# A change to a kernel

A Trainium2 kernel in raw Bass. Each change is traced through the code before it is run; then its result is given, and at the end why.

## The inputs

From the reference program:

~~~python
D_MODEL = 1024
BATCH = 1
SEQ = 128
DEPTH = 2
DEC_BATCH = 1
DEC_SEQ = 512
PAST_LEN = 128
GRID_W = 64
ATTN_WIDTH = 512
N_HEADS = 8
N_KV_HEADS = 2
HEAD_DIM = 64
GQA = N_HEADS // N_KV_HEADS
ROPE_THETA = 10000.0
ROT_PAIRS = HEAD_DIM // 4
Q_BLOCK = 128
SSM_WIDTH = 512
SSM_HEADS = 8
SSM_HEAD_DIM = 64
SSM_GROUPS = 2
SSM_STATE = 64
CONV_W = 5
CHUNK = 128
N_EXPERTS = 16
EC_FACTOR = 2
EXPERT_FF = 1024
EPS = 1e-6
MIX_WIDTH = ATTN_WIDTH + SSM_WIDTH
Q_DIM = N_HEADS * HEAD_DIM
KV_DIM = N_KV_HEADS * HEAD_DIM
BC_DIM = SSM_GROUPS * SSM_STATE
CONV_DIM = SSM_WIDTH + 2 * BC_DIM
IN_DIM = Q_DIM + 2 * KV_DIM + CONV_DIM + SSM_WIDTH + 2 * SSM_HEADS
SPLITS = (Q_DIM, Q_DIM + KV_DIM, Q_DIM + 2 * KV_DIM, Q_DIM + 2 * KV_DIM + CONV_DIM,
          Q_DIM + 2 * KV_DIM + CONV_DIM + SSM_WIDTH)
kernel_name = "hybrid_attn_ssd_ec_diffusion_step"
~~~

The reference program's inputs, by name, type and shape:

~~~text
x_prompt: float32 [1, 128, 1024]
x_sample: float32 [1, 512, 1024]
cache_k: float32 [1, 2, 128, 2, 64]
cache_v: float32 [1, 2, 128, 2, 64]
state_ssm: float32 [1, 2, 2, 8, 64, 64]
c: float32 [1, 1024]
c_ctx: float32 [1024]
norm1: float32 [2, 1024]
norm2: float32 [2, 1024]
ada_w: float32 [2, 1024, 6144]
ada_b: float32 [2, 6144]
w_in: float32 [2, 1024, 2064]
conv_w: float32 [2, 5, 768]
conv_b: float32 [2, 768]
q_norm: float32 [2, 64]
k_norm: float32 [2, 64]
A_log: float32 [2, 2, 8]
dt_bias: float32 [2, 2, 8]
d_skip: float32 [2, 8]
ssm_norm: float32 [2, 512]
w_out: float32 [2, 1024, 1024]
w_router: float32 [2, 1024, 16]
w_gate: float32 [2, 16, 1024, 1024]
w_up: float32 [2, 16, 1024, 1024]
w_down: float32 [2, 16, 1024, 1024]
~~~

## The kernel

This version passes the check below. Parts that the changes do not touch are left out, as marked.

~~~python
from contextlib import ExitStack
import numpy as np
import concourse.bass as bass
from concourse import mybir
F32 = mybir.dt.float32
F32R = mybir.dt.float32r
I32 = mybir.dt.int32
U32 = mybir.dt.uint32
ALU = mybir.AluOpType
ACT = mybir.ActivationFunctionType
AX = mybir.AxisListType
P = 128
D = 1024
KD = D // P
LAYERS = 2
CTX, LAT = 128, 512
TOK = CTX + LAT
NT = TOK // P
HD = 64
HEADS, KVH = 8, 2
GQ = HEADS // KVH
# ... lines 22 to 28 left out
EXP = 16
CAP_L, CAP_C = 64, 16
SLOT = CAP_L + CAP_C
GRP = 32
# ... lines 33 to 35 left out
PAD = 3 * GRP
MAIN = 768
REST = 256
# ... lines 39 to 45 left out
CL = CW + LAT
# ... lines 47 to 50 left out
def build(nc, x_prompt, x_sample, cache_k, cache_v, state, vrows, bparams, rope, ada_first, ada_rest, w_in, w_out,
          w_router, w_exp, x_res, new_k, new_v, new_h):
    ctx = ExitStack()
    with ctx:
# ... lines 55 to 58 left out
        RA = sb("RA", [P, NT * D])
        ident = sb("ident", [P, P])
# ... lines 61 to 94 left out
        idx_g = sb("idx_g", [SLOT, 1], I32)
# ... lines 96 to 106 left out
        RC = tb("RC", [P, NT * D])
# ... lines 108 to 111 left out
        xe = sb("xe", [P, KD, PAD])
        hdT = sb("hdT", [P, KD, PAD])
        ada1 = sb("ada1", [P, KD, 2 * D])
        PS = ctx.enter_context(nc.psum_tensor("PS", [P, 8 * 512], F32))
        def bank(b, n=512):
            return PS[:, b * 512:b * 512 + n]
        x_t = RA[:, :].rearrange("p (t d) -> p t d", t=NT)
# ... lines 119 to 129 left out
        g1b = RE[:, 0:2 * D].rearrange("p (s d) -> p s d", s=2)
        junk = RE[:, 2 * D:3 * D]
        optmp = RF[:, 0:D]
        halves = RA[:, :].rearrange("p (t c) -> p t c", t=NT)
# ... lines 134 to 138 left out
        qtmp = [a.rearrange("p (h d) -> p h d", h=HEADS) for a in (RA[:, 4096:4352], RA[:, 4352:4608], RE[:, 3200:3456], RE[:, 3456:3712])]
# ... lines 140 to 149 left out
        Gm = [halves[:, 2 + i, 0:512].rearrange("p (r g c) -> p r g c", r=2, g=2) for i in range(2)]
        xskip = arena[:, 5120:6144].rearrange("p (r c) -> p r c", r=2)
        ytmp2 = arena[:, W_Q:W_Q + 1024].rearrange("p (r c) -> p r c", r=2)
        xw = [arena[:, 4096 + 1024 * i:5120 + 1024 * i] for i in range(4)]
# ... lines 154 to 160 stand in the diff
        wb = RE[0:HROW + EXP, HALF:2 * HALF]
        topv = RE[0:HROW + EXP, 2 * HALF:2 * HALF + CAP_L]
        mrg = RE[0:EXP, 2 * HALF + CAP_L:2 * HALF + 4 * CAP_L].rearrange("p (i c) -> p i c", i=3)
        lgT = RF[:, 0:TOK]
        xs_early = [arena[:, t * D:(t + 1) * D] for t in range(4)] + [arena[:, W_Q:W_Q + D]]
        oneh = arena[0:SLOT, W_Q + D:W_Q + D + TOK]
        junk0 = arena[:, W_Q + 2 * D:W_Q + 3 * D]
        primes = []
        class Signal:
            def __init__(self, name, per, unit=1, primed=False):
                self.sem = ctx.enter_context(nc.semaphore(name))
                self.per, self.unit = per, unit
                self.one = int(primed)
                if primed:
                    primes.append(self.sem)
            def at(self, l, n):
                return l * (self.per * self.unit) + (n * self.unit + self.one)
        class Chain:
# ... lines 179 to 183 left out
            def link(self, ins):
                self.n += 1
                ins.then_inc(self.sem, 1)
# ... lines 187 to 193 left out
        vec_in = Signal("vec_in", 2, 16)
# ... lines 195 to 208 left out
        vec_ps = Signal("vec_ps", 1)
# ... lines 210 to 311 left out
        idx_rdy = Signal("idx_rdy", EXP + 2)
        idxs_rdy = Signal("idxs_rdy", EXP)
        held = Signal("held", 2 * EXP + 1, primed=True)
# ... lines 315 to 327 stand in the diff
        g2_rdy = Signal("g2_rdy", 1)
        TG_PS, TG_DVE, TG_ACT = (0, 10, 15), (0, 5, 8), (0, 5, 7)
        def unit(u):
# ... lines 331 to 335 left out
        xT_view = PS[:, 3072:4096].rearrange("p (b c) -> p b c", b=2)[:, :, 0:4 * SLOT].rearrange("p b (j s) -> p b j s", s=SLOT)
# ... lines 337 to 341 left out
        def place(n):
# ... lines 343 to 346 left out
        def _(sp):
# ... lines 348 to 370 left out
            for l in range(LAYERS):
# ... lines 372 to 381 left out
                if l:
                    sp.wait_ge(landed.sem, landed.at(l, 0) - 1)
                    sp.dma_start(arena[:, 0:4 * D].rearrange("p (t d) -> p t d", d=D), x_res[0:4 * P, :].rearrange("(t p) d -> p t d", p=P)
# ... lines 385 to 389 left out
                if l:
                    sp.wait_ge(dn_used.sem, dn_used.at(l, 0))
# ... lines 392 to 422 left out
                def down_parts(E):
                    for j in range(2):
                        sp.wait_ge(dn_used.sem, 2 * E + j)
# ... lines 426 to 475 left out
        def _(pe):
            mm = nc.tensor.matmul
            def vectors_turned(l):
                pe.wait_ge(vec_in.sem, vec_in.at(l, 2))
                nc.tensor.transpose(bank(0, VROWS), vr[0:VROWS, :], ident[0:VROWS, 0:VROWS]).then_inc(vec_ps.sem, 1)
            def first_modulation(l, chunks):
                for c in chunks:
                    if c % 2 == 0:
                        pe.wait_ge(ada_in[c // 2].sem, ada_in[c // 2].at(l, 1))
                    for q in range(4):
                        last = mm(PS[32 * q:32 * q + 2, 512:1024], silc[:, c, :], ada1[:, c, q * 512:(q + 1) * 512],
                                  start=(c == 0), stop=(c == KD - 1), skip_group_check=True)
                if c == KD - 1:
                    last.then_inc(ada_used.sem, 1)
            def first_rows(l):
# ... lines 491 to 493 left out
                for i in range(4):
                    last = nc.tensor.transpose(PS[:, 512 + i * P:512 + (i + 1) * P], mrows[:, i * P:(i + 1) * P], ident[:, :])
                last.then_inc(mod_ps.sem, 1)
            def last_rows_spread(l):
                pe.wait_ge(oh_rdy.sem, oh_rdy.at(l - 1, 1))
                for t in range(NT):
                    if t >= 3:
                        pe.wait_ge(x_add.sem, x_add.at(l - 1, t - 2))
                    for h in range(2):
                        o = last_rows(t) + 512 * h
                        last = mm(PS[:, o:o + 512], oneh[:, t * P:(t + 1) * P], ys[:, h * 512:(h + 1) * 512], start=True, stop=True)
# ... lines 505 to 507 left out
            def transpose_groups(l, groups):
                for g in groups:
# ... lines 510 to 512 left out
                    for i in range(4):
                        t, j = (0, 4 * g + i) if g < 2 else (1 + i, g - 2)
                        if i == 0 and g in (0, 2):
                            pe.wait_ge(xn_rdy.sem, xn_rdy.at(l, NT if g else 1))
                        src = xs_early[t] if l else x_t[:, t, :]
                        last = nc.tensor.transpose(bank(group_bank(l, g))[:, i * P:(i + 1) * P], src[:, j * P:(j + 1) * P], ident[:, :])
                    last.then_inc(tg_ps.sem, 1)
# ... lines 520 to 528 stand in the diff
                last.then_inc(xT_ps.sem, 1)
            def gate_up(l, e, E):
                pe.wait_ge(xe_rdy.sem, l * (EXP + 1) + (e + 1))
                for k in range(KD):
# ... lines 533 to 551 stand in the diff
                for k in range(KD):
                    if k % 4 == 0:
                        pe.wait_ge(ew_in[4 + k // 4].sem, E * 16 + 16)
                    w = down_weights(k)
                    flags = dict(stop=(k == KD - 1), skip_group_check=True)
                    first = k == 0
                    tok = lambda grp: hdT[:, k, GRP * grp:GRP * (grp + 1)]
                    for q in range(3):
                        mm(PS[GRP * q:GRP * (q + 1), 1536:2048], tok(q), w[:, 0:512], start=first, **flags)
                    for grp in range(2):
                        mm(PS[96:P, 1536 + grp * REST:1536 + (grp + 1) * REST], tok(grp), w[:, MAIN:D],
                           start=first and grp == 0, **flags)
                    for q in range(3):
                        mm(PS[GRP * q:GRP * (q + 1), 2048:2304], tok(q), w[:, 512:MAIN], start=first, **flags)
                    last = mm(PS[96:P, 2048:2304], tok(2), w[:, MAIN:D], start=first, **flags)
                    if k % 4 == 3:
                        last.then_inc(dn_used.sem, 1)
            pe.wait_ge(dve_consts, 4)
            pe.wait_ge(pool_consts, 5)
            for l in range(LAYERS):
# ... lines 572 to 583 left out
                def project(width, lhs, rhs, midway=None):
# ... lines 585 to 589 left out
                    o = place(n) * 512
                    for k in range(KD):
# ... lines 592 to 596 left out
                        last = mm(PS[:, o:o + width], lhs(k), rhs(k), start=(k == 0), stop=(k == KD - 1))
                    last.then_inc(ip_ps.sem, 1)
                    n += 1
                def rest_of_modulation(c):
                    pe.wait_ge(ada2_in[c % 2].sem, ada2_in[c % 2].at(l, c // 2 + 1))
                    for b in range(2):
                        for q in range(4):
                            last = mm(PS[32 * q:32 * q + 2, (6 + b) * 512:(7 + b) * 512], silc[:, c, :],
                                      ada2[:, c % 2, (4 * b + q) * 512:(4 * b + q + 1) * 512],
                                      start=(c == 0), stop=(c == KD - 1), skip_group_check=True)
                    last.then_inc(ada2_used.sem, 1)
                def conv_tokens(t):
# ... lines 609 to 612 left out
                    for c in range(5):
                        last = nc.tensor.transpose(PS[:, 2048 + c * P:2048 + (c + 1) * P], cv[:, c, conv_cols(t)], ident[:, :])
                    last.then_inc(tok_ps.sem, 1)
                def sums():
                    pe.wait_ge(ip_ev.sem, ip_ev.at(l, 17))
                    pe.wait_ge(a_rdy.sem, a_rdy.at(l, 1))
                    mm(PS[:, 1024:1064], upto[:, :], adt[:, :, 0:8], start=True, stop=True)
                    mm(PS[:, 1064:1104], since[:, :], adt[:, :, 8:16], start=True, stop=True)
                    mm(PS[:, 1104:1144], ones[:, :], adt[:, :, 0:8], start=True, stop=True)
                    mm(PS[:, 1144:1184], ones[:, :], adt[:, :, 8:16], start=True, stop=True).then_inc(cs_ps.sem, 1)
# ... lines 623 to 689 left out
                def within_chunk(t):
                    if t:
                        pe.wait_ge(yd_ev.sem, yd_ev.at(l, t))
                    for r in range(2):
                        pe.wait_ge(w_rdy.sem, w_rdy.at(l, 2 * t + r + 1))
                        pe.wait_ge(xdt_rdy.sem, xdt_rdy.at(l, 2 * t + r + 1))
                        for h in range(8):
                            last = mm(PS[:, 2048 + h * HD:2048 + (h + 1) * HD], EW[t % 2][:, r, h * P:(h + 1) * P],
                                      xdt[t % 2][:, r, h * HD:(h + 1) * HD], start=(r == 0 and h == 0), stop=(r == 1),
                                      skip_group_check=True)
# ... lines 700 to 781 left out
                def qk(u):
# ... lines 783 to 785 left out
                    if u == 0:
                        for m in range(GQ):
                            for g in range(KVH):
                                rows = slice(g * HD, (g + 1) * HD)
                                last = mm(PS[:, 3072 + g * 512 + m * P:3072 + g * 512 + (m + 1) * P], qT[rows, 0, m * P:(m + 1) * P], kT[rows, 0:P],
                                          start=True, stop=True)
                    else:
                        for o, n_, k0 in ((0, LAT, 2 * P), (LAT, P, P)):
                            for g in range(KVH):
                                rows = slice(g * HD, (g + 1) * HD)
# ... lines 796 to 859 left out
                for g in range(5):
# ... lines 861 to 865 left out
                    b = bank((4, 5, 6, 2, 3)[g])
                    for i in range(4):
                        t, j = (1 + i, 3 + g) if g else (0, 4 + i)
                        last = nc.tensor.transpose(b[:, i * P:(i + 1) * P], cat[:, t, j * P:(j + 1) * P], ident[:, :])
# ... lines 870 to 873 left out
                def normed_tile(t):
# ... lines 875 to 878 left out
                    for j in range(KD):
                        o = (4 + 2 * (t % 2)) * 512 + j * P
                        last = nc.tensor.transpose(PS[:, o:o + P], x_t[:, t, j * P:(j + 1) * P], ident[:, :])
                    last.then_inc(tg_ps.sem, 1)
                for t in range(NT):
# ... lines 884 to 888 left out
                    for hlf in range(2):
                        for k in range(KD):
                            o = (t % 2) * 1024 + hlf * 512
                            w = KD * IN_DIM + k * D + hlf * 512
                            last = mm(PS[:, o:o + 512], hT[:, k, t * P:(t + 1) * P], arena[:, w:w + 512],
# ... lines 894 to 898 left out
                def router(o, t0, t1):
                    pe.wait_ge(tg_dve.sem, tg_dve.at(l, TG_DVE[2] + t1))
                    pe.wait_ge(tg_act.sem, tg_act.at(l, TG_ACT[2] + t1))
                    for k in range(0, KD, 4):
                        for q in range(4):
                            last = mm(PS[32 * q:32 * q + EXP, o:o + (t1 - t0) * P], wr[:, k + q, :], hT[:, k + q, t0 * P:t1 * P],
                                      start=(k == 0), stop=(k + 4 == KD), skip_group_check=True)
                    return last
                def logits_turned(o, t0, t1):
                    for t in range(t0, t1):
                        last = nc.tensor.transpose(PS[:, o + (t - t0) * P:o + (t - t0 + 1) * P], lgT[:, t * P:(t + 1) * P], ident[:, :])
# ... lines 910 to 921 left out
                for t in range(NT):
                    last = nc.tensor.transpose(PS[0:EXP, t * P:(t + 1) * P], aff[:, t, :], ident[:, :])
                last.then_inc(affT_ps.sem, 1)
                for s in range(2):
                    for j in range(KD):
                        o = 2048 + (s * KD + j) * P
                        last = nc.tensor.transpose(PS[:, o:o + P], mod[:, 40 + j, s:s + 1].to_broadcast([P, P]), ident[:, :])
                last.then_inc(g2_ps.sem, 1)
                pe.wait_ge(top_rdy.sem, top_rdy.at(l, 1))
                for i in range(2):
                    last = nc.tensor.transpose(PS[0:SLOT, 1024 + i * P:1024 + (i + 1) * P], top[:, i, :], ident[:, :])
# ... lines 933 to 951 stand in the diff
                    first_modulation(l + 1, range(4))
                down(l * EXP + EXP - 1)
                if l + 1 < LAYERS:
# ... lines 955 to 957 left out
        def _(act):
# ... lines 959 to 963 left out
            def move_groups(l, amp, shift):
                for g in range(1, 10, 2):
                    act.wait_ge(tg_ps.sem, tg_ps.at(l, g + 1))
                    b = bank(group_bank(l, g))
# ... lines 968 to 973 left out
            def put(out, in_, a, s):
                if a is None:
                    return A(out, in_, ACT.Copy)
                if s is None:
                    return A(out, in_, ACT.Copy, scale=a)
                return A(out, in_, ACT.Identity, scale=a, bias=s)
            def shifted(l, t):
                act.wait_ge(tg_ps.sem, tg_ps.at(l, TG_PS[2] + t + 1))
                for j in range(4, KD):
                    o = (4 + 2 * (t % 2)) * 512 + j * P
                    last = put(hT[:, j, t * P:(t + 1) * P], PS[:, o:o + P], amp2[:, j, min(t, 1):min(t, 1) + 1],
                               mod[:, 24 + j, min(t, 1):min(t, 1) + 1])
# ... lines 986 to 1004 stand in the diff
                    act.dma_start(x_t[:, 1:NT, :], x_sample.rearrange("(t p) d -> p t d", p=P)).then_inc(x_in.sem, 16)
                act.wait_ge(vp_rdy.sem, vp_rdy.at(l, 1))
                if l == 0:
                    A(silc[:, :, :].rearrange("p k s -> p s k"), vp[:, R_C:R_C + 16].rearrange("p (s k) -> p s k", s=2),
                      ACT.Silu).then_inc(silc_rdy.sem, 1)
                def rows_copied():
                    act.wait_ge(ada_used.sem, ada_used.at(l, 1))
                    act.wait_ge(rows0.sem, rows0.at(l, 1))
                    for q in range(4) if l else (0, 1):
                        last = A(mrows[32 * q:32 * q + 2, :], PS[32 * q:32 * q + 2, 512:1024], ACT.Copy)
# ... lines 1015 to 1031 left out
                def evac(out, in_):
                    nonlocal n
                    act.wait_ge(ip_ps.sem, ip_ps.at(l, n + 1))
                    A(out, in_, ACT.Copy).then_inc(ip_ev.sem, 1)
                    n += 1
                def conv_silu(c):
                    act.wait_ge(conv_rdy.sem, conv_rdy.at(l, c + 1))
                    A(cv[:, c, :], cv[:, c, :], ACT.Silu).then_inc(xs_rdy.sem, 1)
                for c in range(NC_):
                    evac(xin[:, c, CW + 2:CW + 2 + LAT], bank(place(n)))
                    evac(xin[:, c, 2:2 + CTX], bank(place(n), CTX))
# ... lines 1043 to 1047 left out
                def keys_evac(t):
                    nonlocal n
                    b = bank(place(n))
                    act.wait_ge(ip_ps.sem, ip_ps.at(l, n + 1))
                    A(kv_t[:, t, :], b[:, 0:256], ACT.Copy)
                    A(dtr[:, t, :], b[:, 256:272], ACT.Copy).then_inc(ip_ev.sem, 1)
                    n += 1
                def queries_evac(t):
                    evac(q_t[:, t, :].rearrange("p (m g d) -> p g m d", m=GQ, g=KVH),
                         bank(place(n)).rearrange("p (g m d) -> p g m d", g=KVH, m=GQ))
                def tokens_evac(t):
                    act.wait_ge(tok_ps.sem, tok_ps.at(l, t + 1))
                    A(tokx[:, t, :], PS[:, 2048:2688], ACT.Copy).then_inc(tok_ev.sem, 1)
# ... lines 1061 to 1072 left out
                def queries_out(t):
                    act.wait_ge(qT_ps.sem, qT_ps.at(l, t + 1))
                    A(qT[:, t, 0:512], bank((5, 1, 2, 3, 1)[t]), ACT.Copy).then_inc(qT_rdy.sem, 1)
# ... lines 1076 to 1110 left out
                for t in range(NT):
                    if t == 0:
                        act.wait_ge(hf_ps.sem, hf_ps.at(l, 1))
                        act.wait_ge(h0_ps.sem, h0_ps.at(l, 1))
                        A(hst[:, :, :, :].rearrange("p r m c -> p (r m c)"), bank(6), ACT.Copy).then_inc(hf_ev.sem, 1)
# ... lines 1116 to 1122 left out
                    A(z_t[:, t, :], bank(place(n)), ACT.Silu).then_inc(ip_ev.sem, 1)
                    n += 1
                    if t == NT - 2:
                        act.wait_ge(kT_ps.sem, kT_ps.at(l, 1))
                        A(kT, PS[:, 1024:1792], ACT.Copy).then_inc(kT_rdy.sem, 1)
# ... lines 1128 to 1136 left out
                def unnormed(n):
# ... lines 1138 to 1140 left out
                    A(o_sb, bank(7), ACT.Copy).then_inc(o_cp.sem, 1)
# ... lines 1142 to 1165 left out
                A(g1b[:, 0, :], PS[:, 0:1024], ACT.Copy)
                A(g1b[:, 1, :], PS[:, 1024:2048], ACT.Copy).then_inc(g1_rdy.sem, 1)
                unnormed(GQ)
                for g in (1, 3):
                    act.wait_ge(tg_ps.sem, tg_ps.at(l, TG_PS[1] + g + 1))
                    A(hT[:, 3 + g, CTX:TOK], bank((4, 5, 6, 2, 3)[g]), ACT.Copy, scale=vp[:, R_SN + g - 1:R_SN + g]).then_inc(tg_act.sem, 1)
# ... lines 1172 to 1183 left out
                A(lgT[:, 0:3 * P], PS[:, 1024:1024 + 3 * P], ACT.Copy).then_inc(lg_cp.sem, 1)
                shifted(l, NT - 1)
                act.wait_ge(lg_ps.sem, lg_ps.at(l, 2))
                A(lgT[:, 3 * P:TOK], PS[:, 1536:1536 + 2 * P], ACT.Copy).then_inc(lg_cp.sem, 1)
# ... lines 1188 to 1190 left out
                act.wait_ge(stored.sem, stored.at(l, 2 * NT))
                A(g2r[0:CAP_L, :], PS[0:CAP_L, 3072:4096], ACT.Copy)
                for st in range(2):
# ... lines 1194 to 1204 stand in the diff
            chain = Chain(dve, "dve_chain", DVE_LINKS)
            first = Chain(dve, "dve_first", DVE_FIRST)
            loop = Chain(dve, "dve_loop", DVE_LOOP)
            link = chain.link
            def also(sig, ins, l, n):
                ins.then_inc(sig.sem, 1)
# ... lines 1211 to 1219 left out
            def move_groups(l, amp, shift):
                for g in range(0, 10, 2):
                    dve.wait_ge(tg_ps.sem, tg_ps.at(l, g + 1))
                    b = bank(group_bank(l, g))
# ... lines 1224 to 1234 left out
                return V.tensor_scalar(out, in_, a, s, ALU.mult, ALU.add)
            def column(ch, l, e, i, out, sig):
                ins = V.tensor_scalar(out, col[:, i, bass.ds(e, 1)] if not isinstance(e, int) else col[:, i, e:e + 1],
# ... lines 1238 to 1262 stand in the diff
                V.tensor_scalar(gcur[:, :].unsqueeze(2), gall[:, :, e:e + 1] if isinstance(e, int) else gall[:, :, bass.ds(e, 1)],
                                1.0, None, ALU.mult).then_inc(idxs_rdy.sem, 1)
                dve.wait_ge(idxs_rdy.sem, E + 1)
                dve.wait_ge(dn_used.sem, 2 * E + 3)
                V.scalar_tensor_tensor(ys[:, 0:MAIN], PS[0:SLOT, 1536:1536 + MAIN], gcur[0:SLOT, 0:1], g2r[:, 0:MAIN],
                                       ALU.mult, ALU.mult)
                for g, n in enumerate((GRP, GRP, CAP_C)):
                    o = 1536 + g * REST
                    ins = V.scalar_tensor_tensor(ys[GRP * g:GRP * g + n, MAIN:D], PS[PAD:PAD + n, o:o + REST], gcur[PAD:PAD + n, g:g + 1],
                                                 g2x[0:n, g // 2, :], ALU.mult, ALU.mult)
                ins.then_inc(ys_rdy.sem, 1)
            def vectors_in(l):
                dve.wait_ge(vec_ps.sem, vec_ps.at(l, 1))
                also(vp_rdy, V.tensor_copy(vp[:, :], bank(0, VROWS)), l, 1)
                V.memset(mrows, 0.0).then_inc(rows0.sem, 1)
            def last_slots(l):
                dve.wait_ge(iota_ps.sem, iota_ps.at(l, 1))
                for t in range(NT):
                    ins = V.tensor_scalar(oneh[:, t * P:(t + 1) * P], PS[0:SLOT, 1024:1024 + P], float(t * P - 1), col[:, 1, EXP - 1:EXP],
                                          ALU.add, ALU.is_equal)
                ins.then_inc(oh_rdy.sem, 1)
# ... lines 1284 to 1293 left out
            for l in range(LAYERS):
# ... lines 1295 to 1297 left out
                def rows_copied():
                    dve.wait_ge(ada_used.sem, ada_used.at(l, 1))
                    dve.wait_ge(rows0.sem, rows0.at(l, 1))
                    for q in (2, 3):
                        ins = V.tensor_copy(mrows[32 * q:32 * q + 2, :], PS[32 * q:32 * q + 2, 512:1024])
                    ins.then_inc(rows_dve.sem, 1)
                def modulation(b, place):
                    src = place.rearrange("p (i q c) -> p q i c", i=4, q=4)[:, :, :, 0:2]
                    return V.tensor_tensor(mod[:, 16 * b:16 * b + 16, :].rearrange("p (q i) s -> p q i s", q=4), src,
                                           vp[:, 16 * b:16 * b + 16].rearrange("p (q i) -> p q i", q=4).unsqueeze(3).broadcast_to([P, 4, 4, 2]), ALU.add)
                def first_rows():
# ... lines 1309 to 1311 left out
                    link(modulation(0, bank(1)))
# ... lines 1313 to 1318 left out
                def added(t):
                    dve.wait_ge(oh_ps.sem, oh_ps.at(l - 1, t + 1))
                    o = last_rows(t)
                    V.tensor_tensor(xs_early[t], PS[:, o:o + D], xs_early[t], ALU.add).then_inc(x_add.sem, 1)
                if l:
# ... lines 1324 to 1326 left out
                    mean_eps(l, 0, 0, D)
# ... lines 1328 to 1345 left out
                for c in range(NC_):
                    dve.wait_ge(tap0.sem, tap0.at(l, c + 1))
                    for w in range(1, CONV_W):
                        r_ = R_CW + w * NC_ + c
                        ins = V.scalar_tensor_tensor(cv[:, c, :], xin[:, c, w:w + CL], vp[:, r_:r_ + 1], cv[:, c, :], ALU.mult, ALU.add)
                        if w < CONV_W - 1:
                            link(ins)
                    ins.then_inc(conv_rdy.sem, 1)
# ... lines 1354 to 1375 left out
                for q in (2, 3):
                    ins = V.tensor_copy(mrows2[32 * q:32 * q + 2, :, :], PS[32 * q:32 * q + 2, 3072:4096].rearrange("p (b c) -> p b c", b=2))
                ins.then_inc(rows_dve2.sem, 1)
# ... lines 1379 to 1382 left out
                for h in range(KVH):
# ... lines 1384 to 1393 left out
                    ins = V.tensor_tensor(hi, ktmp[2], ktmp[3], ALU.add)
                    if h == KVH - 1:
                        ins.then_inc(k_rdy.sem, 1)
# ... lines 1397 to 1405 left out
                for g in range(2):
                    rows = slice(g * HD, (g + 1) * HD)
# ... lines 1408 to 1434 left out
                def masked(t):
                    dve.wait_ge(G_ps.sem, G_ps.at(l, 2 * t + 2))
                    for r in range(2):
                        G2 = bank(5, 256).rearrange("p (g c) -> p g c", g=2)
                        ins = V.tensor_tensor(Gm[t % 2][:, r, :, :], G2, (upto, since)[r][:, :].unsqueeze(1).broadcast_to([P, 2, P]), ALU.mult)
                    also(gm_rdy, ins, l, t + 1)
                def weights(t):
                    for r in range(2):
                        dve.wait_ge(e_rdy.sem, e_rdy.at(l, 2 * t + r + 1))
                        for g in range(2):
                            e_ = EW[t % 2][:, r, g * 512:(g + 1) * 512].rearrange("p (h i) -> p h i", h=GQ)
                            ins = V.tensor_tensor(e_, e_, Gm[t % 2][:, r, g, :].unsqueeze(1).broadcast_to([P, GQ, P]), ALU.mult)
                        ins.then_inc(w_rdy.sem, 1)
                masked(0)
                weights(0)
                for s in range(4):
                    dve.wait_ge(S_ps.sem, S_ps.at(l, s + 1))
                    if s == 0:
                        V.tensor_copy(hctx.rearrange("p r c -> p (r c)"), bank(4)).then_inc(h_rdy.sem, 1)
# ... lines 1454 to 1459 left out
                def tile_out(t):
                    y = cat[:, t, 512:1024]
                    dve.wait_ge(skip_rdy.sem, skip_rdy.at(l, t + 1))
                    if t:
                        dve.wait_ge(y_ps.sem, y_ps.at(l, t))
                        for r in range(2):
                            off = PS[:, 3072:4096].rearrange("p (g r c) -> p g r c", g=2, r=2)[:, :, r, :].rearrange("p g (h c) -> p g h c", c=HD)
                            ins = V.tensor_tensor(ytmp2[:, r, :].rearrange("p (g h c) -> p g h c", g=2, c=HD), off,
# ... lines 1468 to 1506 left out
                def attended(n):
# ... lines 1508 to 1510 left out
                    V.tensor_tensor(out, shape(bank(7)), shape(o_sb), ALU.mult).then_inc(o_ev.sem, 1)
                def maxima(u):
                    t, m = unit(u)
                    dve.wait_ge(s_ps.sem, s_ps.at(l, u + 1))
                    for g in range(KVH):
                        if u == 0:
                            ins = V.tensor_reduce(nmax[:, 0, :, g:g + 1], bank(6 + g).rearrange("p (m s) -> p m s", m=GQ),
                                                  AX.X, ALU.max, negate=True)
                        else:
                            ins = V.tensor_reduce(nmax[:, t, m, g:g + 1], PS[:, g * 1024:g * 1024 + LAT + P], AX.X, ALU.max, negate=True)
                        ins.then_inc(max_rdy.sem, 1)
# ... lines 1522 to 1539 left out
                for g in (0, 2, 4):
                    dve.wait_ge(tg_ps.sem, tg_ps.at(l, TG_PS[1] + g + 1))
                    b = bank((4, 5, 6, 2, 3)[g])
                    if g:
                        ins = V.tensor_scalar(hT[:, 3 + g, CTX:TOK], b, vp[:, R_SN + g - 1:R_SN + g], None, ALU.mult)
                    else:
                        for i in range(4):
                            ins = V.tensor_scalar(hT[:, 4 + i, 0:CTX], b[:, i * P:(i + 1) * P], vp[:, R_SN + i:R_SN + i + 1], None, ALU.mult)
                    ins.then_inc(tg_dve.sem, 1)
# ... lines 1549 to 1551 left out
                def shifted(t):
                    dve.wait_ge(tg_ps.sem, tg_ps.at(l, TG_PS[2] + t + 1))
                    st = min(t, 1)
                    for j in range(4):
                        o = (4 + 2 * (t % 2)) * 512 + j * P
                        ins = V.tensor_scalar(hT[:, j, t * P:(t + 1) * P], PS[:, o:o + P], amp2[:, j, st:st + 1], mod[:, 24 + j, st:st + 1],
                                              ALU.mult, ALU.add)
                    ins.then_inc(tg_dve.sem, 1)
# ... lines 1560 to 1563 left out
                for t in range(NT - 1):
                    dve.wait_ge(op_ps.sem, op_ps.at(l, t + 1))
                    also(x2_rdy, gated(t, slice(0, D), op_ev, t + 1), l, t + 1)
                    if t:
                        shifted(t - 1)
                    mean_eps(l, 2, t, D)
# ... lines 1570 to 1578 left out
                mean_eps(l, 2, NT - 1, D)
# ... lines 1580 to 1583 left out
                for i, (o, t0, t1) in enumerate(((3072, 0, 3), (3584, 3, 5))):
                    dve.wait_ge(lgt_ps.sem, lgt_ps.at(l, i + 1))
                    lg = PS[:, o:o + (t1 - t0) * P].rearrange("p (t q c) -> p t q c", t=t1 - t0, q=4)[:, :, :, 0:EXP].rearrange("p t q e -> p t e q")
                    ins = V.tensor_reduce(aff[:, t0:t1, :], lg, AX.X, ALU.add)
                link(ins)
# ... lines 1589 to 1601 left out
                for i in range(CAP_L // 8):
# ... lines 1603 to 1605 left out
                    if i + 1 < CAP_L // 8:
                        ins = V.match_replace(nxt, topv[:, o], cur, -1.0)
                        V.max_index(topu[:, o], topv[:, o], cur)
                        link(ins)
# ... lines 1610 to 1628 left out
                V.memset(xe[:, :, SLOT:PAD], 0.0)
                V.tensor_copy(gall[0:SLOT, 0, :], PS[0:SLOT, 1024:1024 + EXP])
                for g, n in enumerate((GRP, GRP, CAP_C)):
                    V.tensor_copy(gall[PAD:PAD + n, g, :], PS[GRP * g:GRP * g + n, 1024:1024 + EXP])
                also(col_rdy, V.tensor_copy(col[:, :, 0:EXP], PS[0:SLOT, 1024:1280].rearrange("p (i e) -> p i e", i=2)[:, :, 0:EXP]), l, 1)
# ... lines 1634 to 1651 stand in the diff
                    vectors_in(l + 1)
                    last_slots(l)
                rows_out(l, EXP - 1, l * EXP + EXP - 1)
        @block.gpsimd
        def _(pool):
# ... lines 1657 to 1662 left out
            G.memset(ident[:, :], 0.0).then_inc(pool_consts, 1)
            pool.wait_ge(pool_consts, 2)
            pool.wait_ge(dve_consts, 4)
            G.affine_select(out=ident[:, :], in_=ident[:, :], compare_op=ALU.not_equal, fill=1.0, base=0,
# ... lines 1667 to 1675 left out
            def gather():
                G.indirect_dma_start(out=xg, out_offset=None, in_=xn_dram[:, :],
                                     in_offset=bass.IndirectOffsetOnAxis(ap=idx_g[:, 0:1], axis=0),
                                     ).then_inc(gathered.sem, 16)
            def scatter(E, before):
                pool.wait_ge(ys_rdy.sem, E + 2)
                hold_here(before)
                G.indirect_dma_start(out=x_res[:, :], out_offset=bass.IndirectOffsetOnAxis(ap=idx_s[:, 0:1], axis=0),
# ... lines 1684 to 1688 left out
            for l in range(LAYERS):
# ... lines 1690 to 1742 left out
                pool.wait_ge(stored.sem, stored.at(l, 2 * NT))
                pool.wait_ge(tg_ps.sem, tg_ps.at(l, 20))
                pool.wait_ge(idx_rdy.sem, idx_rdy.at(l, 1))
# ... lines 1746 to 1752 stand in the diff
                next_gather(1, held.at(l, 1))
                next_gather(2, held.at(l, 2))
                with pool.Fori(1, EXP - 1) as e:
                    E = l * EXP + e
# ... lines 1757 to 1764 left out
                pool.wait_ge(gathered.sem, gathered.at(l, EXP + 1))
            land(LAYERS * EXP - 1)
DVE_LINKS, DVE_FIRST, DVE_LOOP = 101, 2, 1
def rope_table():
    t = np.arange(LAT)
    inv = (10000.0 ** (-np.arange(16, dtype=np.float32) / np.float32(16))).astype(np.float32)
    ang = np.concatenate([(t // GRID_W).astype(np.float32)[:, None] * inv,
                          (t % GRID_W).astype(np.float32)[:, None] * inv], axis=1)
    tab = np.zeros((TOK, 64), np.float32)
    tab[:, 0:32] = 1.0
    tab[CTX:, 0:32] = np.cos(ang)
    tab[CTX:, 32:64] = np.sin(ang)
    return np.ascontiguousarray(tab.reshape(NT, P, 64).transpose(1, 0, 2))
def by_pairs(w_out):
    heads = w_out[:, 0:HEADS * HD].reshape(LAYERS, KVH, GQ, HD, D).transpose(0, 2, 1, 3, 4).reshape(LAYERS, HEADS * HD, D)
    return np.concatenate([heads, w_out[:, HEADS * HD:]], axis=1)
def input_groups(w_in):
    by_rows = lambda w: w.reshape(LAYERS, KD, P, -1).transpose(0, 2, 1, 3).reshape(LAYERS, P, -1)
    chunks = [by_rows(w_in[..., 768 + c * P:768 + (c + 1) * P]) for c in range(NC_)]
    steps = np.concatenate([w_in[..., 512:768], w_in[..., 2048:2064]], axis=-1)
    return np.concatenate([by_rows(w_in[..., 1536:2048]), *chunks, by_rows(steps), by_rows(w_in[..., 0:512])], axis=-1)
def expert_slabs(w_gate, w_up, w_down):
# ... lines 1787 to 1794 stand in the diff
    from concourse.bass_utils import run_bass_kernel_spmd
    a = {k: np.asarray(v) for k, v in inputs.items()}
    L = LAYERS
    both = lambda v: np.broadcast_to(v.reshape(1, 8, P), (L, 8, P))
    arrays = {
        "x_prompt": a["x_prompt"].reshape(CTX, D),
        "x_sample": a["x_sample"].reshape(LAT, D),
        "cache_k": a["cache_k"].reshape(L, P, P),
        "cache_v": a["cache_v"].reshape(L, P, P),
        "state": a["state_ssm"].reshape(L, 2, HEADS, HD, HD),
        "vrows": np.concatenate([
            a["ada_b"].reshape(L, 48, P), a["norm1"].reshape(L, 8, P), a["norm2"].reshape(L, 8, P),
            a["ssm_norm"].reshape(L, 4, P), a["conv_b"].reshape(L, NC_, P),
            a["conv_w"].reshape(L, CONV_W * NC_, P), both(a["c_ctx"]), both(a["c"])], axis=1),
        "bparams": np.concatenate([
            a["q_norm"], a["k_norm"], a["A_log"].reshape(L, 16), a["dt_bias"].reshape(L, 16), a["d_skip"]], axis=1),
        "rope": rope_table(),
        "ada_first": a["ada_w"][..., 0:2 * D], "ada_rest": a["ada_w"][..., 2 * D:], "w_in": input_groups(a["w_in"]), "w_out": by_pairs(a["w_out"]), "w_router": a["w_router"],
        "w_exp": expert_slabs(a["w_gate"], a["w_up"], a["w_down"]),
    }
    arrays = {k: np.ascontiguousarray(v) for k, v in arrays.items()}
    outs = {"x_res": (TOK, D), "new_k": (L, P, P), "new_v": (L, P, P), "new_h": (L, 2, HEADS, HD, HD)}
# ... lines 1817 to 1821 left out
    x = np.asarray(r["x_res"])
    return (x[0:CTX].reshape(1, CTX, D), x[CTX:TOK].reshape(1, LAT, D),
            np.asarray(r["new_k"]).reshape(1, L, CTX, KVH, HD), np.asarray(r["new_v"]).reshape(1, L, CTX, KVH, HD),
            np.asarray(r["new_h"]).reshape(1, L, 2, HEADS, HD, HD))
~~~

## The check

Each version is built for the chip and then run in the instruction-level simulator with its race detector on. The run must end, and the outputs must be finite and agree with the reference within bounds. A version can fail by a data race, a semaphore race, a deadlock, NaN or inf, wrong values, a read of memory that it has not written, or a refusal by the build. The simulator fills memory that was never written with NaN and refuses most reads of bytes that still belong to an earlier tile.

## Change 1, to the kernel above

~~~diff
--- before.py
+++ after.py
@@ -154,7 +154,9 @@
         sqtmp = RF[:, 2048:2560]
         xg = RA[0:SLOT, 0:D]
         ys = RA[0:SLOT, D:2 * D]
-        hid = RA[:, 2 * D:2 * D + MAIN]
+        hid = RA[:, 2 * D:2 * D + MAIN].rearrange("p (g c) -> p g c", g=3)
+        xq = RA[:, 4 * D:4 * D + KD * PAD].rearrange("p (j s) -> p j s", j=KD)
+        xg_rows = RA[0:PAD, 0:D].rearrange("p (j c) -> p j c", j=KD)
         g2r = RA[0:SLOT, 3 * D:4 * D]
         g2x = RA[96:P, 3 * D:3 * D + 2 * REST].rearrange("p (s c) -> p s c", s=2)
         wa = RE[0:HROW + EXP, 0:HALF]
@@ -315,13 +317,13 @@
         gathered = Signal("gathered", EXP + 1, 16)
         scattered = Signal("scattered", EXP, 16)
         landed = Signal("landed", EXP, primed=True)
-        xT_ps = Signal("xT_ps", EXP + 1)
+        xT_ps = Signal("xT_ps", 1)
+        xq_rdy = Signal("xq_rdy", EXP)
         xe_rdy = Signal("xe_rdy", EXP + 1)
         gu_used = Signal("gu_used", 4 * EXP)
         dn_used = Signal("dn_used", 2 * EXP, primed=True)
-        sg_rdy = Signal("sg_rdy", 3 * EXP)
-        hm_rdy = Signal("hm_rdy", 3 * EXP)
-        ht_ps = Signal("ht_ps", EXP)
+        sg_rdy = Signal("sg_rdy", EXP)
+        hm_rdy = Signal("hm_rdy", EXP)
         hd_rdy = Signal("hd_rdy", EXP)
         ys_rdy = Signal("ys_rdy", EXP, primed=True)
         g2_ps = Signal("g2_ps", 1)
@@ -520,9 +522,8 @@
             def transposed(l, use):
                 pe.wait_ge(tg_dve.sem, tg_dve.at(l, (TG_DVE[1:] + (13,))[use]))
                 pe.wait_ge(tg_act.sem, tg_act.at(l, (TG_ACT[1:] + (12,))[use]))
-            def tokens_in(l, e):
-                n = l * (EXP + 1) + e
-                pe.wait_ge(gathered.sem, n * 16 + 16)
+            def first_tokens(l):
+                pe.wait_ge(gathered.sem, l * (EXP + 1) * 16 + 16)
                 for k in range(8):
                     o = (6 + k // 4) * 512 + (k % 4) * SLOT
                     last = nc.tensor.transpose(PS[:, o:o + SLOT], xg[:, k * P:(k + 1) * P], ident[0:SLOT, 0:SLOT])
@@ -533,19 +534,12 @@
                     if k % 2 == 0:
                         pe.wait_ge(ew_in[k // 2].sem, E * 16 + 16)
                     w = gate_up_weights(k)
-                    for c in range(3):
+                    for g in range(3):
                         for q in range(4):
-                            grp, col_ = (q, c) if q < 3 else (c, 3)
-                            last = mm(PS[GRP * q:GRP * (q + 1), c * 512:(c + 1) * 512], xe[:, k, GRP * grp:GRP * (grp + 1)],
-                                      w[:, col_, :], start=(k == 0), stop=(k == KD - 1), skip_group_check=True)
+                            last = mm(PS[GRP * q:GRP * (q + 1), g * 512:(g + 1) * 512], xe[:, k, GRP * g:GRP * (g + 1)],
+                                      w[:, q, :], start=(k == 0), stop=(k == KD - 1), skip_group_check=True)
                     if k % 2:
                         last.then_inc(gu_used.sem, 1)
-            def hidden(E):
-                pe.wait_ge(hm_rdy.sem, 3 * E + 3)
-                for j in range(6):
-                    o = 2560 + j * P if j < 4 else (6 + j - 4) * 512 + 384
-                    last = nc.tensor.transpose(PS[:, o:o + P], hid[:, j * P:(j + 1) * P], ident[:, :])
-                last.then_inc(ht_ps.sem, 1)
             def down(E):
                 pe.wait_ge(ys_rdy.sem, E + 1)
                 pe.wait_ge(hd_rdy.sem, E + 1)
@@ -933,19 +927,13 @@
                 last.then_inc(col_ps.sem, 1)
                 pe.wait_ge(col_rdy.sem, col_rdy.at(l, 1))
                 pe.wait_ge(g2_rdy.sem, g2_rdy.at(l, 1))
-                tokens_in(l, 0)
+                first_tokens(l)
                 gate_up(l, 0, l * EXP)
-                tokens_in(l, 1)
-                pe.wait_ge(xe_rdy.sem, xe_rdy.at(l, 2))
-                hidden(l * EXP)
                 with pe.Fori(1, EXP) as e:
                     E = l * EXP + e
+                    pe.wait_ge(hm_rdy.sem, E)
                     gate_up(l, e, E)
-                    pe.wait_ge(hd_rdy.sem, E)
-                    tokens_in(l, e + 1)
                     down(E - 1)
-                    pe.wait_ge(xe_rdy.sem, l * (EXP + 1) + (e + 2))
-                    hidden(E)
                 if l + 1 < LAYERS:
                     vectors_turned(l + 1)
                     mm(PS[:, 1024:1024 + P], ones[:, :], upto[:, :], start=True, stop=True).then_inc(iota_ps.sem, 1)
@@ -986,19 +974,9 @@
                 last.then_inc(tg_act.sem, 1)
             def silu_gate(E):
                 act.wait_ge(gu_used.sem, 4 * E + 4)
-                A(hid[0:PAD, 0:512], PS[0:PAD, 0:512], ACT.Silu).then_inc(sg_rdy.sem, 1)
-                A(hid[0:PAD, 512:MAIN], PS[0:PAD, 1024:1024 + REST], ACT.Silu).then_inc(sg_rdy.sem, 1)
-                A(hid[PAD:P, :].rearrange("p (g c) -> p g c", g=3),
-                  PS[PAD:P, 0:1536].rearrange("p (g c) -> p g c", g=3)[:, :, 0:REST], ACT.Silu).then_inc(sg_rdy.sem, 1)
-            def hidden_in(E):
-                act.wait_ge(ht_ps.sem, E + 1)
-                low = bank(5).rearrange("p (j s) -> p j s", j=4)
-                high = PS[:, 3072:4096].rearrange("p (j s) -> p j s", j=2)[:, :, 384:512]
-                A(hdT[:, 0:4, :], low[:, :, 0:PAD], ACT.Copy)
-                A(hdT[:, 4:6, :], high[:, :, 0:PAD], ACT.Copy)
-                for g in range(2):
-                    A(hdT[:, 6:8, GRP * g:GRP * (g + 1)], low[:, 2 * g:2 * g + 2, PAD:P], ACT.Copy)
-                A(hdT[:, 6:8, 2 * GRP:PAD], high[:, :, PAD:P], ACT.Copy).then_inc(hd_rdy.sem, 1)
+                if not isinstance(E, int) or E:
+                    act.wait_ge(hd_rdy.sem, E)
+                A(hid, PS[:, 0:1536].rearrange("p (g c) -> p g c", g=3)[:, :, 0:REST], ACT.Silu).then_inc(sg_rdy.sem, 1)
             for l in range(LAYERS):
                 if l == 0:
                     act.dma_start(x_t[:, 0, :], x_prompt).then_inc(x_in.sem, 16)
@@ -1194,11 +1172,8 @@
                     A(g2x[:, st, :], PS[PAD:P, 3072 - 1024 * st + MAIN:3072 - 1024 * st + D], ACT.Copy)
                 A(g2r[CAP_L:SLOT, :], PS[CAP_L:SLOT, 2048:3072], ACT.Copy).then_inc(g2_rdy.sem, 1)
                 silu_gate(l * EXP)
-                hidden_in(l * EXP)
                 with act.Fori(1, EXP) as e:
-                    E = l * EXP + e
-                    silu_gate(E)
-                    hidden_in(E)
+                    silu_gate(l * EXP + e)
         @block.vector
         def _(dve):
             V = nc.vector
@@ -1238,25 +1213,38 @@
                                       1.0, None, ALU.mult)
                 if sig:
                     ins.then_inc(sig.sem, 1)
-            def tokens_in(ch, l, e):
-                n = l * (EXP + 1) + e
-                dve.wait_ge(xT_ps.sem, n + 1)
+            def first_tokens(ch, l):
+                dve.wait_ge(xT_ps.sem, xT_ps.at(l, 1))
+                scaled(ch, xT_view)
+            def scaled(ch, place):
                 for i, (m, op) in enumerate(((amp2[:, :, :], ALU.mult), (mod[:, 24:32, :], ALU.add))):
                     for st, a, w in ((1, 0, CAP_L), (0, CAP_L, CAP_C)):
                         v = m[:, :, st:st + 1].rearrange("p (b j) s -> p b j s", b=2).broadcast_to([P, 2, 4, w])
-                        rows = xT_view[:, :, :, a:a + w]
+                        rows = place[:, :, :, a:a + w]
                         out = xe[:, :, a:a + w].rearrange("p (b j) s -> p b j s", b=2) if i else rows
                         ins = V.tensor_tensor(out, rows, v, op)
                     if i == 0:
                         ch.link(ins)
                 ins.then_inc(xe_rdy.sem, 1)
+            def tokens_turned(l, e):
+                dve.wait_ge(gathered.sem, (l * (EXP + 1) + e) * 16 + 16)
+                dve.wait_ge(xe_rdy.sem, l * (EXP + 1) + e)
+                for g in range(3):
+                    for q in range(4):
+                        ins = V.transpose(xq[GRP * q:GRP * (q + 1), :, GRP * g:GRP * (g + 1)],
+                                          xg_rows[GRP * g:GRP * (g + 1), :, GRP * q:GRP * (q + 1)])
+                ins.then_inc(xq_rdy.sem, 1)
+            def tokens_in(ch, l, e):
+                dve.wait_ge(xq_rdy.sem, l * EXP + e)
+                scaled(ch, xq.rearrange("p (b j) s -> p b j s", b=2))
             def times_up(E):
-                rest = PS[PAD:P, 0:1536].rearrange("p (g c) -> p g c", g=3)[:, :, REST:512]
-                hrest = hid[PAD:P, :].rearrange("p (g c) -> p g c", g=3)
-                for i, (h_, up) in enumerate(((hid[0:PAD, 0:512], PS[0:PAD, 512:1024]),
-                                              (hid[0:PAD, 512:MAIN], PS[0:PAD, 1024 + REST:1536]), (hrest, rest))):
-                    dve.wait_ge(sg_rdy.sem, 3 * E + (i + 1))
-                    V.tensor_tensor(h_, h_, up, ALU.mult).then_inc(hm_rdy.sem, 1)
+                dve.wait_ge(sg_rdy.sem, E + 1)
+                V.tensor_tensor(hid, hid, PS[:, 0:1536].rearrange("p (g c) -> p g c", g=3)[:, :, REST:512], ALU.mult).then_inc(hm_rdy.sem, 1)
+            def hidden_turned(E):
+                dve.wait_ge(hm_rdy.sem, E + 1)
+                dve.wait_ge(dn_used.sem, 2 * E + 1)
+                V.transpose(hdT[:, :, :].rearrange("p b (g s) -> p g b s", g=3),
+                            hid.rearrange("p g (b r) -> p g b r", r=GRP)).then_inc(hd_rdy.sem, 1)
             def rows_out(l, e, E):
                 dve.wait_ge(landed.sem, E + 1)
                 column(None, l, e, 1, idx_s[:, :], None)
@@ -1634,18 +1622,22 @@
                 chain.end()
                 first.start(l)
                 column(first, l, 0, 1, idx_g[:, :], idx_rdy)
-                tokens_in(first, l, 0)
+                first_tokens(first, l)
                 column(first, l, 1, 1, idx_g[:, :], idx_rdy)
+                tokens_turned(l, 1)
+                column(first, l, 2, 1, idx_g[:, :], idx_rdy)
                 times_up(l * EXP)
                 tokens_in(first, l, 1)
-                column(first, l, 2, 1, idx_g[:, :], idx_rdy)
+                hidden_turned(l * EXP)
                 first.end()
                 with dve.Fori(1, EXP) as e:
                     E = l * EXP + e
                     loop.start(l * (EXP - 1) + e - 1)
+                    tokens_turned(l, e + 1)
+                    column(loop, l, e + 2, 1, idx_g[:, :], idx_rdy)
                     times_up(E)
                     tokens_in(loop, l, e + 1)
-                    column(loop, l, e + 2, 1, idx_g[:, :], idx_rdy)
+                    hidden_turned(E)
                     rows_out(l, e - 1, E - 1)
                     loop.end()
                 if l + 1 < LAYERS:
@@ -1746,7 +1738,10 @@
                 hold_here(held.at(l, 0))
                 gather()
                 def next_gather(e, before):
-                    pool.wait_ge(xT_ps.sem, l * (EXP + 1) + e)
+                    if isinstance(e, int) and e == 1:
+                        pool.wait_ge(xT_ps.sem, xT_ps.at(l, 1))
+                    else:
+                        pool.wait_ge(xq_rdy.sem, l * EXP + e - 1)
                     pool.wait_ge(idx_rdy.sem, idx_rdy.at(l, 1) + e)
                     hold_here(before)
                     gather()
@@ -1787,8 +1782,8 @@
     n = LAYERS * EXP
     g = w_gate.reshape(n, 4, 2, P, FF).transpose(0, 1, 3, 2, 4)
     u = w_up.reshape(n, 4, 2, P, FF).transpose(0, 1, 3, 2, 4)
-    d = w_down.reshape(n, 2, 4, P, D).transpose(0, 1, 3, 2, 4).reshape(n, 2, P, 4096)
-    gu = np.concatenate([g[..., 0:512], u[..., 0:512], g[..., 512:MAIN], u[..., 512:MAIN], g[..., MAIN:], u[..., MAIN:]], axis=-1)
+    d = w_down.reshape(n, 4, KD, GRP, D).transpose(0, 2, 1, 3, 4).reshape(n, 2, 4, P, D).transpose(0, 1, 3, 2, 4).reshape(n, 2, P, 4096)
+    gu = np.concatenate([w[..., q * REST:(q + 1) * REST] for q in range(4) for w in (g, u)], axis=-1)
     return np.concatenate([gu.reshape(n, 4, P, 4096), d], axis=1).reshape(n, 6 * P, 4096)
 def kernel(**inputs):
     import concourse.bacc as bacc
~~~

### Trace

1. The diff, hunk by hunk.
- Views: `hid` becomes [128,3,256]. New `xq` is RA columns 4096:4864, and `xg_rows` is RA[0:96, 0:1024].
- Signals: `xT_ps` is now 1 per layer, `xq_rdy` is new (16), `sg_rdy`/`hm_rdy` go from 48 to 16, and `ht_ps` is gone.
- PE: `tokens_in` becomes `first_tokens`, `gate_up` uses bank g for token group g and quadrant q for feature block q, and `hidden` is gone.
- PE loop: the waits on `hd_rdy` and the second `xe_rdy` go, and `hm_rdy >= E` is added at the head.
- ACT: one `silu_gate` instruction with a wait on `hd_rdy`, and `hidden_in` is gone.
- DVE: `scaled`, `tokens_turned`, one-instruction `times_up` and `hidden_turned` are added, and the loop is reordered.
- Pool: `next_gather` waits on `xq_rdy` for e > 1.
- Host: `w_down` and the gate/up columns are reordered.

2. Do the weights match? Quadrant q of `w[:, q, :]` holds 256 gate columns q*256.. and then the 256 matching up columns, since the concatenation iterates q and then (g, u). Its width is 4*512 = 2048, as before. PS rows 32q+s of bank g hold token 32g+s, with gate in 0:256 and up in 256:512. `silu_gate` reads 0:256 and `times_up` reads 256:512. This closes on the shapes.

3. Does the down transpose match? The input is hid[32q+s, g, 32b+r] and the output is hdT[32q+r, b, 32g+s]. That is feature 256q+32b+r. `w_down.reshape(n,4,8,32,D).transpose(0,2,1,3,4)` puts row 256q+32b+r at k=b, partition 32q+r. It matches. The Trainium skill gives the Vector transpose as independent 32x32 blocks, which is what both new transposes need.

4. Token transpose: xg_rows[32g+s, j, 32q+p] is feature 128j+32q+p, and it lands at xq[32q+p, j, 32g+s]. That is right. Rows 80..95 are not written by the gather. They belong to `x_t` tile 0, written earlier, and `scaled` takes only columns 0:80, so the junk stops in `xq`. xe[:, :, 80:96] is zeroed by the memset.

5. `xq` covers x_t tile 4, which is stored to DRAM. `tokens_turned(l,1)` waits on `gathered`, and Pool waits for `stored.at(l, 2*NT)` before gathering. Closed.

6. Counts for l=0. `tokens_turned(1)` wants gathered 32 and xe_rdy 1. `first_tokens` gives 1. In the loop at e=1, `tokens_turned(2)` wants gathered 48 and xe_rdy 2, which `tokens_in(1)` gives. At e=15, `tokens_turned(16)` wants gathered 272 and xe_rdy 16. For l=1, e=1 it wants xe_rdy 17+2=19, after 17+2 increments. `xq_rdy` for `tokens_in(e)` is 16l+e, and 16 increments come per layer. They agree.

7. Can `tokens_in(e+1)` overwrite `xe` under gate_up(e)? `times_up(E)` stands before it and waits for sg_rdy E+1, which follows `gu_used` 4E+4, the last k of that gate_up. Closed.

8. `idx_g`: column e+2 follows the wait for gather e+1. `xg`: gather e waits for xq_rdy 16l+e-1, the end of the read of gather e-1. Closed.

9. `hid`: silu E waits for hd_rdy E, the transpose of expert E-1. `hdT`: hidden_turned(E) waits for dn_used 2E+1, and the primed count after down(E-1) is 1+2E. Closed.

10. Is there a cycle? gate_up(e+1) needs hm_rdy E+1 and tokens_in(e+1), both before hidden_turned(E). down(E) needs hd_rdy E+1 and ys_rdy E+1, the latter from rows_out(E-1), which waits for dn_used 2E+1 from down(E-1). PE issues gate_up(e+1) before down(E), and nothing in that gate_up needs down(E). No cycle.

11. Banks 0..2 within the loop: gate_up(e) waits `hm_rdy >= E`, the end of times_up(E-1), so the next expert cannot overwrite gates or ups still being read.

12. What takes over that protection after the last trip? The old PE trip ended with `hidden(E)`, whose `hm_rdy >= 3E+3` meant that ACT and DVE had finished with banks 0..2 of this expert. In the new trip e=15, l=0, PE waits hm_rdy 15, runs gate_up(15), then down(14), and leaves the loop. down(14) waits for ys_rdy 15 and hd_rdy 15. The second is hidden_turned(14), and the first is rows_out(13). Neither covers silu_gate(15) or times_up(15).

13. Next on PE comes `vectors_turned(1)`: `vec_in` at (1,2), then a transpose into `bank(0, VROWS)`. Then `mm(PS[:, 1024:1024 + P], ones...)` writes bank 2 with no wait of its own, and `first_modulation(1, range(4))` writes bank 1. Meanwhile ACT reads columns 0:256 of banks 0..2 for expert 15 after gu_used 64, and DVE reads 256:512 after sg_rdy 16. DVE may be held in tokens_turned(16) for a gather. `down(14)` lasts a while but is not an ordering.

14. Might `vec_in` order them? It is a DMA of the layer's vectors, and its issuing lines are left out. The changed hunks add no SP wait on `hm_rdy`, and nothing printed ties that DMA to times_up(15). `down(15)` would wait hd_rdy 16, but it is placed after these writes. The next `hm_rdy` wait is in layer 1.

15. The overlap is in bytes too: bank 0 columns 0:VROWS hold gate values, and bank 2 columns 0:128 hold gate values for tokens 64..79. The Trainium skill says that TensorE writes and ScalarE or VectorE accesses to one bank and quadrant at once are a collision.

16. Weighing: layouts, counts and loop handshakes hold. The uncovered place is the exit of the layer 0 expert loop, where PE writes banks 0, 1 and 2 with no order against expert 15's reads by ACT and DVE. It is missing on every schedule, so a race report is expected ahead of any wrong value.

Verdict before the run: it fails with a data race (chance of passing: 7 in 100).

### Result

The version failed with a data race.

~~~text
PsumBankConflict: PSUM bank conflict (core 0): PE WRITE(PS) and the earlier DVE READ(PS) both use PSUM bank 0, partitions 0-31, and nothing orders them: the earlier instruction is DVE instruction #842 and engine PE is only synchronized with DVE instructions through #828.
Prior Instruction I-5882 : DVE TensorTensor wait:S[sg_rdy]>=R[DVE_tmp_5854] out=[dt.float32@RA_set+2048:[[5120, 128], [1, 768]]] in=[dt.float32@RA_set+2048:[[5120, 128], [1, 768]], dt.float32@PS_set+256:[[4096, 128], [512, 3], [1, 256]]] op=AluOpType.mult  update:S[hm_rdy]++1
Current Instruction I-2140 :  PE Matmult wait:S[vec_in]>=64 out=[dt.float32@PS_set:[[4096, 128], [1, 120]]] in=[dt.float32@ident_set:[[128, 120], [1, 120]], dt.float32@vr_set:[[128, 120], [1, 128]]] start_tensor_calc=True stop_tensor_calc=True is_transpose=True tile_size=(128, 128) tile_position=(0, 0)  update:S[vec_ps]++1
~~~

## Trying a fix

Steps 12 and 13 found this. DVE #842 is the expert's `times_up`, still reading bank 0; PE's transpose in `vectors_turned` passed `vec_in` 64 but knows DVE only through #828. PE needs the last `hm_rdy` before it, which also covers banks 1 and 2.

~~~diff
--- before.py
+++ after.py
@@ -936,4 +936,5 @@
                     down(E - 1)
                 if l + 1 < LAYERS:
+                    pe.wait_ge(hm_rdy.sem, hm_rdy.at(l, EXP))
                     vectors_turned(l + 1)
                     mm(PS[:, 1024:1024 + P], ones[:, :], upto[:, :], start=True, stop=True).then_inc(iota_ps.sem, 1)
~~~

`hm_rdy.at(0, EXP)` is 16, reached when `times_up(15)` ends; that follows `sg_rdy` 16, so ACT's read has ended too. The next increment needs layer 1's first `gate_up`, so it comes after this wait. `times_up(15)` needs gate_up(15), `hd_rdy` 15 and the last gather, and nothing printed ties these to PE work after `down(14)`, so no cycle is expected. The remaining risk is a second fault at the layer boundary or in left-out lines. Chance of passing: 85 in 100.

The patched version passed the check.

The run confirms that the race of expert 15's multiply with layer 1's first transpose is gone and that no deadlock or wrong value stood behind it; the patched version was not run on a chip. The message reports missing order, so "still reading bank 0" says more than it shows. The patch cures the fault with one wait. It gives up only the unsafe overlap at the layer boundary and no part of the change; the printed code shows no other place to mend.

## Why change 1 failed

The rule that decides the case is the message's own: two engines that use one PSUM bank and the same partitions need an order between them, even where their columns are disjoint, as 0:120 and 256:512 are here. Before the change, `hidden(E)` at the end of every trip supplied it with its wait for `hm_rdy` 3E+3, the last trip included.

The Trainium skill says the chip does not arbitrate a TensorE write against a VectorE read in one bank and quadrant: the run ends with status 1004, and the colliding reads mostly return wrong data. A chip is exposed whenever the two overlap; `down` lying between may often hide it (not run).

The trace in hindsight. The trace's forecast was right and reached the real cause. Step 12 decided it, by asking what the removed `hidden(E)` had covered once the loop ends; step 13 named the transpose that the message reports. The result settles step 14's doubt: `vec_in` does not order PE behind the multiply, though the issuing lines are left out. Step 15's byte overlap concerns ACT's gate reads; the reported DVE pair shares the bank and the partitions but no bytes. The patched version bears out the layouts and loop counts in the simulator.

To carry over. When a wait moves from a loop trip's end to the next trip's head, check what the last trip now leaves uncovered, and which PSUM banks the code after the loop writes.
